# A change to a kernel

A Trainium2 kernel in Tile. Each change is traced through the code before it is run; then its result is given, and at the end why.

## The inputs

From the reference program:

~~~python
D_MODEL = 1024
BATCH = 1
SEQ = 256
DEPTH = 1
CHUNK = 64
Q_BLOCK = 128
EPS = 1e-6
MLA_HEADS = 8
MLA_NOPE = 64
MLA_ROPE = 32
MLA_QK = MLA_NOPE + MLA_ROPE
MLA_V = 64
MLA_Q_LORA = 384
MLA_KV_LORA = 256
ROPE_THETA = 10000.0
DIFF_HEADS = 4
DIFF_HEAD_DIM = 64
DIFF_V = 2 * DIFF_HEAD_DIM
REL_BUCKETS = 32
REL_MAX_DIST = 128
MIX_WIDTH = MLA_HEADS * MLA_V + DIFF_HEADS * DIFF_V
IN_WIDTHS = (MLA_Q_LORA, MLA_KV_LORA, MLA_ROPE,
             DIFF_HEADS * 2 * DIFF_HEAD_DIM, DIFF_HEADS * 2 * DIFF_HEAD_DIM, DIFF_HEADS * DIFF_V)
IN_WIDTH = sum(IN_WIDTHS)
IN_SPLITS = np.cumsum(IN_WIDTHS)[:-1].tolist()
N_GROUPS = 4
EXPERTS_PER_GROUP = 4
N_EXPERTS = N_GROUPS * EXPERTS_PER_GROUP
TOP_K = 2
D_EXPERT = 512
DEPTH_2 = 2
N_META = 16
CHUNK_2 = 128
PAD = CHUNK_2 - N_META
CONV_A_WIDTH = D_MODEL
CONV_A_K = 3
SSD_HEAD_DIM = 64
SSD_HEADS = D_MODEL // SSD_HEAD_DIM
SSD_INNER = SSD_HEADS * SSD_HEAD_DIM
SSD_GROUPS = 4
SSD_STATE = 128
SSD_CONV_K = 4
RET_HEADS = 4
def setup_inputs(seed=0):
    out = dict(first_inputs(seed))
    for name, value in second_inputs(seed + 1).items():
        if name != "x":
            out[name + "_2"] = value
    return out
def setup_inputs(seed=0):
    import zlib
    import numpy as np
    out = dict(_drawn_inputs(seed))
    spreads = {}
    factors = {'mla_cq_g': 8.0,
     'mla_ckv_g': 3.457,
     'mla_q_g': 7.144,
     'mla_k_g': 6.988,
     'diff_q_g': 4.896,
     'diff_k_g': 6.652,
     'b_rg': 22.204,
     'b_re': 45.457,
     'ssd_conv_b_2': 2.92,
     'ssd_norm_2': 31.898,
     'norm_ffn_post_2': 3.184,
     'diff_subln_g': 3.257,
     'norm_mix_post_2': 2.767}
    for name, (base, spread) in spreads.items():
        noise = np.random.default_rng([zlib.crc32(name.encode()), seed]).standard_normal(out[name].shape)
        drawn = base * np.exp(spread * noise) if base else spread * noise
        out[name] = __import__('jax').numpy.asarray(drawn.astype(out[name].dtype))
    for name, factor in factors.items():
        out[name] = (out[name] * factor).astype(out[name].dtype)
    return out
~~~

## The kernel

This version passes the check below. Parts that the changes do not touch are left out, as marked.

~~~python
import math
from contextlib import ExitStack
import numpy as np
import concourse.bass as bass
import concourse.bacc as bacc
import concourse.tile as tile
from concourse import mybir
from concourse._compat import with_exitstack
from concourse.bass_utils import run_bass_kernel_spmd as _run
F32 = mybir.dt.float32
F32R = mybir.dt.float32r
BF16 = mybir.dt.bfloat16
I32 = mybir.dt.int32
AF = mybir.ActivationFunctionType
ALU = mybir.AluOpType
AX = mybir.AxisListType
P = 128
D = 1024
KD = D // P
SEQ = 256
META = 16
T2 = SEQ + META
EPS = 1e-6
NEG = -1e30
NEXP = 16
DFF = 2816
KFF = DFF // P
def _chunks(w, per):
    k, f = w.shape
    kt, mt = k // P, f // P
    a = w.reshape(kt, P, mt // per, per, P).transpose(2, 1, 3, 0, 4)
    return np.ascontiguousarray(a).reshape(mt // per, P, per * kt * P)
def _rowsets(w, per):
    k, f = w.shape
    a = w.reshape(k // P // per, per, P, f).transpose(0, 2, 1, 3)
    return np.ascontiguousarray(a).reshape(k // P // per, P, per * f)
def _cols(v):
    return np.ascontiguousarray(v.reshape(-1, P).T)
ROPE4 = np.concatenate([np.arange(16), 16 + np.arange(16), 16 + np.arange(16), np.arange(16)])
QROWS = np.concatenate([np.arange(64), 64 + ROPE4])
QROWS2 = np.concatenate([64 + ROPE4, np.arange(64)])
KPE = np.concatenate([np.arange(32), np.arange(32), ROPE4[32:], ROPE4[32:]])
C1 = {}
C2 = {}
CC = {}
def _pack_cols(parts, index):
    at = 0
    out = []
    for name, a in parts:
        assert a.shape[0] == P and a.ndim == 2, name
        index[name] = (at, a.shape[1])
        at += a.shape[1]
        out.append(a)
    return np.ascontiguousarray(np.concatenate(out, axis=1))
def _rows(a, n=P):
    r = np.zeros((n, a.shape[1]), a.dtype)
    r[: a.shape[0]] = a
    return r
def _consts():
# ... lines 60 to 92 left out
    thrc = np.tile(np.array(thr, f32), 4)[:, None]
# ... lines 94 to 105 left out
    for h in range(4):
        lg = np.log(1.0 - 2.0 ** (-5.0 - h))
        c = np.arange(T2)
        full = np.where(c[None, :] >= p[:, None], np.exp(lg * np.maximum(c[None, :] - p[:, None], 0)), 0.0) / 16.0
        dec.append(full.astype(f32))
    m16 = _rows(np.where(np.arange(16)[None, :] < np.arange(16)[:, None], NEG, 0.0).astype(f32))
# ... lines 112 to 114 left out
def pack(i):
# ... lines 116 to 130 left out
    parts = c1 + [
# ... lines 132 to 135 left out
        ("kg", np.tile(kg[:64], 2)[:, None]), ("kpg", kg[64:][KPE][:, None]),
        ("dqg", np.tile(f["diff_q_g"][0], 2)[:, None]), ("dkg", np.tile(f["diff_k_g"][0], 2)[:, None]),
# ... lines 138 to 167 left out
    def mix(*ws):
        return np.stack([a.reshape(D, -1, P) for a in ws], axis=2).reshape(D, -1)
# ... lines 170 to 184 left out
        at = np.cumsum([0, D, D, D, D, 2 * D, 16, D, D, D, D, D, D, D, 4 * D])
        ab, ac, ax, z, xbc, _, rq, rk, rv, rg, sq, sk, sv, gt = [w[:, at[j]:at[j + 1]] for j in range(14)]
        o[f"sb{l}"] = _chunks(np.concatenate([sv, mix(sq, sk)], axis=1), 2)
        def heads(*ws):
            return np.concatenate([a.reshape(D, 4, -1) for a in ws], axis=2).reshape(D, -1)
# ... lines 190 to 202 left out
def kernel_body(ctx, tc, a, out, dbg=None):
    nc = tc.nc
    ET = mybir.EngineType
    PS = bass.MemoryType.PSUM
    const = ctx.enter_context(tc.tile_pool(name="const", bufs=1))
    wp = ctx.enter_context(tc.tile_pool(name="wp", bufs=3))
    sp = ctx.enter_context(tc.tile_pool(name="sp", bufs=3))
    hp = ctx.enter_context(tc.tile_pool(name="hp", bufs=1))
    mp = ctx.enter_context(tc.tile_pool(name="mp", bufs=1))
    act = nc.scalar.activation
    V = nc.vector
    def mm(o, l, r, start, stop):
        nc.tensor.matmul(o, l, r, start=start, stop=stop, skip_group_check=True)
    def stt(o, in0, s, in1, op0, op1):
        V.scalar_tensor_tensor(o, in0, s, in1, op0, op1)
    def show(name, ap):
        if dbg is not None and name in dbg:
            nc.sync.dma_start(dbg[name], ap)
    def hold(tag):
        return hp.tile([P, KD, T2], F32, name=tag, tag=tag)
    def raw_in(src, w=2048):
        raw = wp.tile([P, 2048], F32, name="raw", tag="raw")
        nc.sync.dma_start(raw[:, :w], src)
        return raw
    def split(s, n_el, pool=None):
        wh = (pool or sp).tile([P, 1024], F32R, name="wh", tag="wh")
        wl = (pool or sp).tile([P, 1024], F32R, name="wl", tag="wl")
        act(wh[:, :n_el], s, AF.Copy)
        V.tensor_sub(wl[:, :n_el], s, wh[:, :n_el].bitcast(F32))
        return wh, wl
    def wstream(src, kt, per, n):
        unit = max(1, 8 // kt)
        def units():
            for ci in range(n):
                raw = raw_in(src[ci], per * kt * P)
                for u in range(0, per, unit):
                    nu = min(unit, per - u)
                    n_el = nu * kt * P
                    yield nu, split(raw[:, u * kt * P:u * kt * P + n_el], n_el)
        def wk(w_, m):
            return lambda k: w_[:, (m * kt + k) * P:(m * kt + k + 1) * P]
# ... lines 244 to 246 left out
    def acc_fm(ps, wh, wl, kt, xh, xl, k0=0, start=True, stop=True, cols=None):
        c = cols or slice(0, P)
        for k in range(kt):
            mm(ps, wh(k)[:, c], xh[k0 + k], start and k == 0, False)
            mm(ps, wh(k)[:, c], xl[k0 + k], False, False)
        for k in range(kt):
            mm(ps, wl(k)[:, c], xh[k0 + k], False, stop and k == kt - 1)
# ... lines 254 to 268 left out
    ident = const.tile([P, P], F32, name="ident")
    nc.sync.dma_start(ident, a["ident"])
    ones = const.tile([P, P], F32, name="ones")
    nc.gpsimd.memset(ones, 1.0)
    nones = const.tile([P, P], F32, name="nones")
    nc.gpsimd.memset(nones, -1.0)
    eps = const.tile([P, 1], F32, name="eps")
    nc.gpsimd.memset(eps, EPS)
    identb = const.tile([P, P], BF16, name="identb")
    V.tensor_copy(identb, ident)
    def mk_hilo(pool, tag):
        def f(src, w):
            hi = pool.tile([P, T2], F32R, name=tag, tag=tag)[:, :w]
            lo = pool.tile([P, T2], F32R, name=tag, tag=tag)[:, :w]
            act(hi, src, AF.Copy)
            V.tensor_sub(lo, src, hi.bitcast(F32))
            return hi, lo
        return f
    def mk_rstd(scr):
        def f(ps, w, n, parts=P):
            r = scr(w, parts)
            act(r, ps, AF.Ln, scale=1.0 / n, bias=eps[:parts])
            act(r, r, AF.Exp, scale=-0.5)
            return r
        return f
    def sigm(scr, ps, w, eng=None):
        e = scr(w)
        act(e, ps, AF.Exp, scale=-1.0)
        (eng or V).tensor_scalar(e, e, 1e18, 1.0, ALU.min, ALU.add)
        act(e, e, AF.Ln)
        act(e, e, AF.Exp, scale=-1.0)
        return e
    mod = mp.tile([P, 48], F32, name="mod")
    cs = mp.tile([P, 8], F32, name="cs")
    cls = []
    for l in range(2):
        cl = mp.tile([P, a["cl"].shape[2]], F32, name=f"cl{l}")
        cls.append(cl)
    gate = mp.tile([P, 2, 16], F32, name="gate")
    sel = mp.tile([P, 2, 16], F32, name="sel")
    cnt = mp.tile([1, 1], I32, name="cnt")
    x1 = []
    moe = ExitStack()
    hm = moe.enter_context(tc.tile_pool(name="hm", bufs=1))
    def hbig(n):
        return hm.tile([P, 1024], F32R, name=f"hb{n}", tag=f"hb{n}")
    front = ExitStack()
    fp = front.enter_context(tc.tile_pool(name="fp", bufs=1))
    fs = front.enter_context(tc.tile_pool(name="fs", bufs=8))
    fw = front.enter_context(tc.tile_pool(name="fw", bufs=2))
    f2 = front.enter_context(tc.tile_pool(name="f2", bufs=4))
    ff = front.enter_context(tc.tile_pool(name="ff", bufs=6))
    fb = front.enter_context(tc.tile_pool(name="fb", bufs=4))
    fa = front.enter_context(tc.tile_pool(name="fa", bufs=2))
    pg = front.enter_context(tc.tile_pool(name="pg", bufs=2, space=PS))
    py = front.enter_context(tc.tile_pool(name="py", bufs=4, space=PS))
    pn = front.enter_context(tc.tile_pool(name="pn", bufs=1, space=PS))
    pb = front.enter_context(tc.tile_pool(name="pb", bufs=1, space=PS))
    def scr(w, parts=P):
        return fs.tile([P, 384], F32, name="s", tag="s")[:parts, :w]
    def fsc(w, parts=P):
        return ff.tile([P, SEQ], F32, name="f", tag="f")[:parts, :w]
    def keep(tag, w=SEQ, dt=F32):
        return fp.tile([P, w], dt, name=tag, tag=tag)
    def psg(w=512):
        return pg.tile([P, 512], F32, name="g", tag="g")[:, :w]
    def psy(w=512):
        return py.tile([P, 512], F32, name="y", tag="y")[:, :w]
    def psn(w=512):
        return pn.tile([P, 512], F32, name="n", tag="n")[:, :w]
    def psb(w=512):
        return pb.tile([P, 512], F32, name="b", tag="b")[:, :w]
    def khilo(tag, src, w=SEQ, big=None):
        t = keep(big or tag, 2 * w, F32R)
        hi, lo = t[:, :w], t[:, w:]
        act(hi, src, AF.Copy)
        V.tensor_sub(lo, src, hi.bitcast(F32))
        return hi, lo
    def sumsq(srcs, w, sc_, lhs=None):
        ps = psn(w)
        for n, s in enumerate(srcs):
            q = sc_(w)
            act(q, s, AF.Square)
            mm(ps, lhs if lhs is not None else ones, q, n == 0, n == len(srcs) - 1)
        return ps
    rstd_f = mk_rstd(fsc)
    rstd_s = mk_rstd(scr)
    ct, cv = mp.tile([P, 8], F32, name="ct"), mp.tile([P, 8], F32, name="cv")
# ... lines 357 to 361 left out
    half2 = fp.tile([P, 2, P], F32, name="half2")
# ... lines 363 to 365 left out
    onez = fp.tile([P, 15], F32, name="onez")
    nc.gpsimd.memset(onez, 0.0)
    nc.gpsimd.memset(onez[:, 7:8], 1.0)
    csz = fp.tile([P, KD, 15], F32, name="csz")
    nc.gpsimd.memset(csz, 0.0)
    V.tensor_copy(csz[:, :, 7], cs)
    def ada(group, eng):
        ps = psb(P)
        held = []
        for n, (ci, e) in enumerate(eng):
            if e is not None and group < 2:
                raw = raw_in(a["w_ada"][group * 4 + ci])
            else:
                raw = fw.tile([P, 2048], F32, name="araw", tag="araw")
                nc.sync.dma_start(raw, a["w_ada"][group * 4 + ci])
            rv = raw.rearrange("p (m k c) -> p m k c", m=2, k=KD)
            if e is not None:
                accu = fa.tile([P, 2, P], F32, name="accu", tag="accu")
# ... lines 384 to 406 left out
        rows = fp.tile([8, P], F32, name="rows", tag="rows")
        V.tensor_copy(rows, ps[:8])
        cp = psb(8)
        nc.tensor.transpose(cp, rows, ident[:8, :8])
        s = slice(group * 8, group * 8 + 8)
        V.tensor_tensor(mod[:, s], cp, k1("b_ada")[:, s], ALU.add)
        yield
    def chain(*gs):
        for g in gs:
            yield from g
    def take(g, n):
        for _ in range(n):
            next(g, None)
    def mcol(group):
        return mod[:, group * 8:group * 8 + 8]
    c1 = fp.tile([P, a["c1"].shape[1]], F32, name="c1")
    def k1(n):
        s, w = C1[n]
        return c1[:, s:s + w]
    G_ = nc.gpsimd
    late = ((0, G_), (1, None), (2, V), (3, None))
    adas = chain(ada(0, ((0, None), (1, V), (2, None), (3, V))), ada(1, ((0, None), (1, V), (2, None), (3, V))), *[ada(n, late) for n in range(2, 5)], ada(5, tuple((n, None) for n in range(4))))
    posi = fp.tile([P, 320], I32, name="posi")
    nc.scalar.dma_start(posi, a["pos"])
    nc.scalar.dma_start(c1, a["c1"])
    posf = fp.tile([P, 320], F32, name="posf")
    V.tensor_copy(posf, posi)
    take(adas, 3)
    xall = hold("h")
    nc.sync.dma_start(xall[:, :, META:], a["xT"])
    x = [xall[:, k, META:] for k in range(KD)]
    take(adas, 5)
    iota = const.tile([P, SEQ], F32, name="iota")
    nc.scalar.dma_start(iota, a["iota"])
    for l in range(2):
        nc.scalar.dma_start(cls[l], a["cl"][l])
    m_att = fp.tile([P, 384], BF16, name="m_att")
    nc.gpsimd.tensor_copy(m_att, k1("m_att"))
    sh1, sc1, g1, sh2, sc2, g2 = [mcol(n) for n in range(6)]
    colA = mp.tile([P, 16], F32, name="colA")
# ... lines 447 to 479 left out
    for r0, cc in ((64, slice(0, SEQ)), (0, slice(SEQ, 2 * SEQ))):
        act(csq[r0:r0 + 32, cc], csk[0:32], AF.Copy)
        act(csq[r0 + 32:r0 + 64, cc], csk[64:96], AF.Copy)
    dps = psb(4)
    mm(dps, k1("step")[:32], k1("relb")[:32], True, True)
    delta = mp.tile([P, 4], F32, name="delta")
    V.tensor_copy(delta, dps)
    dblk = mp.tile([P, 4, 4], F32, name="dblk")
    V.tensor_tensor(dblk, k1("kblk").unsqueeze(2).broadcast_to([P, 4, 4]), delta.unsqueeze(1).broadcast_to([P, 4, 4]), ALU.mult)
    dpart, dres = [], dblk.rearrange("p k h -> p (k h)")
    for n in range(3):
        d = mp.tile([P, 16], BF16, name=f"dp{n}")
        V.tensor_copy(d, dres)
        if n < 2:
            r = mp.tile([P, 16], F32, name=f"dr{n}")
# ... lines 495 to 497 left out
    thr = fp.tile([P, 64], F32, name="thr")
    V.tensor_scalar(thr, posf[:, SEQ:], k1("thr"), None, ALU.subtract)
    bias = fp.tile([P, 384, 4], F32, name="bias")
    def bias_gen():
        for qt, n in ((0, 0), (1, 0), (1, 1)):
            bps = psb().rearrange("p (k h) -> p k h", h=4)
            for g in range(32):
                gk = n * 32 + g
                sm = fb.tile([P, P], BF16, name="sm", tag="sm", bufs=8)
# ... lines 507 to 513 left out
            V.tensor_tensor(bias[:, o], bps, k1("m_att")[:, o].unsqueeze(2).broadcast_to([P, 128, 4]), ALU.add)
            yield
    biases = bias_gen()
    st = wstream(a["w_in"], KD, 2, 7)
    dvt = [keep(f"dv{j}", 512) for j in range(2)]
    dqs, dks = [], []
    def diff_proj():
        pss = [psy(), psy()]
        yield from tok_rows(pss, a["w_dv"], 4, hh, hl)
        for j in range(2):
            act(dvt[j], pss[j], AF.Copy)
        for m in range(4):
            for lst, col, nm in ((dqs, "dqg", "dq"), (dks, "dkg", "dk")):
                ps = psg(SEQ)
                acc_fm(ps, *next(st), KD, hh, hl)
                r = rstd_f(sumsq([ps], SEQ, fsc, k1("blk64")), SEQ, 64)
                t = keep(f"{nm}{m}")
                stt(t, ps, k1(col), r, ALU.mult, ALU.mult)
                lst.append(t)
                yield
    dproj = diff_proj()
    cqs, ckvs = [], []
    for m in range(5):
        ps = psg(SEQ)
        acc_fm(ps, *next(st), KD, hh, hl)
        t = keep(f"cqkv{m}")
        act(t, ps, AF.Copy)
        take(biases, 2)
        (cqs if m < 3 else ckvs).append(t)
    def normed(tag, ts, n, cols):
        r = rstd_f(sumsq(ts, SEQ, fsc), SEQ, n)
        hs, ls = [], []
        for k, t in enumerate(ts):
            u = fsc(SEQ)
            stt(u, t, cols[:, k:k + 1], r, ALU.mult, ALU.mult)
            hi, lo = khilo(f"{tag}{k}", u)
            hs.append(hi)
            ls.append(lo)
        return hs, ls
    ckh, ckl = normed("ckv", ckvs, 256, k1("ckv"))
    ps = psg(SEQ)
    acc_fm(ps, *next(st), KD, hh, hl)
    sqt = fsc(SEQ)
    act(sqt[:32], ps[:32], AF.Square)
    kps = psn(SEQ)
    mm(kps, ones[:32], sqt[:32], True, True)
    kss = keep("kss")
    act(kss, kps, AF.Copy)
    kp = fsc(SEQ)
    stt(kp, ps, k1("kpg"), csk, ALU.mult, ALU.mult)
    take(dproj, 1)
    take(biases, 2)
    yps = psn(SEQ)
    mm(yps, k1("ysum"), kp, True, True)
    ysb = keep("ysb")
    act(ysb, yps, AF.Copy)
    cqh, cql = normed("cq", cqs, 384, k1("cq"))
    def fs2():
        return f2.tile([P, 2, SEQ], F32, name="f2", tag="f2")
    st2 = wstream(a["w_uk"], 2, 4, 1)
    ks = []
    for m in range(4):
        ps = psg(SEQ)
        acc_fm(ps, *next(st2), 2, ckh, ckl)
        q = fsc(SEQ)
        act(q, ps, AF.Square)
        take(dproj, 1)
        sps = psn().rearrange("p (i t) -> p i t", i=2)
        for i in range(2):
            mm(sps[:, i], half2[:, i], q, i == 0, True)
        r = fs2()
        V.tensor_tensor(r, sps, kss.unsqueeze(1).broadcast_to([P, 2, SEQ]), ALU.add)
        act(r, r, AF.Ln, scale=1.0 / 96, bias=eps)
        act(r, r, AF.Exp, scale=-0.5)
        for i in range(2):
            nr, pr = slice(64 * i, 64 * i + 64), slice(64 - 64 * i, 128 - 64 * i)
            t = keep(f"cqkv{2 * m + i}")
            stt(t[nr], ps[nr], k1("kg")[nr], r[nr, i], ALU.mult, ALU.mult)
            V.tensor_tensor(t[pr], ysb[pr], r[pr, i], ALU.mult)
            ks.append(t)
        take(biases, 3)
    mvt = [keep(f"mv{j}", 512) for j in range(2)]
    pss = [psg(), psg()]
    for _ in tok_rows(pss, a["w_uv"], 2, ckh, ckl):
        pass
    for j in range(2):
        act(mvt[j], pss[j], AF.Copy)
    def softmax_rows(s, o, scale):
        mx = fb.tile([P, 8], F32, name="mx", tag="mx")
        cut = (slice(0, 128), slice(128, 384))
        for n, c in enumerate(cut):
            V.tensor_reduce(mx[:, n:n + 1], s[:, c], AX.X, ALU.max)
        V.tensor_scalar(mx[:, 2:4], mx[:, 0:2], -scale, None, ALU.mult)
        for n, c in enumerate(cut):
            act(o[:, c], s[:, c], AF.Exp, scale=scale, bias=mx[:, 2 + n:3 + n], accum_out=mx[:, 4 + n:5 + n])
        V.reciprocal(mx[:, 6:8], mx[:, 4:6])
        return [(c, mx[:, 6 + n:7 + n]) for n, c in enumerate(cut)]
    def pT_of(pm):
        ps = psy(384)
        for n in range(3):
            nc.tensor.transpose(ps[:, n * P:(n + 1) * P], pm[:, n * P:(n + 1) * P], ident)
        t = scr(384)
        act(t, ps, AF.Copy)
        return t
    cat_h, cat_l = [], []
    st2 = wstream(a["w_uq"], 3, 2, 4)
    qs = []
    def mla_q():
        ps = psg().rearrange("p (i t) -> p i t", i=2)
        for i in range(2):
            acc_fm(ps[:, i], *next(st2), 3, cqh, cql, start=i == 0)
        q = fs2()
        act(q, ps, AF.Square)
        sps = psn().rearrange("p (i t) -> p i t", i=2)
        for i in range(2):
            mm(sps[:, i], k1("o96b" if i else "o96"), q[:, i], i == 0, True)
        r = fs2()
        act(r, sps, AF.Ln, scale=1.0 / 96, bias=eps)
        act(r, r, AF.Exp, scale=-0.5)
        t = keep(f"qp{len(qs) // 2}", 2 * SEQ)
        tv = t.rearrange("p (i t) -> p i t", i=2)
        for i in range(2):
            stt(tv[:, i], ps[:, i], k1("qg")[:, i:i + 1], r[:, i], ALU.mult, ALU.mult)
        V.tensor_tensor(t, t, csq, ALU.mult)
        qs.extend([tv[:, 0], tv[:, 1]])
    def mla_a(h):
        s = psy(384)
        mm(s, identb, m_att, True, False)
        mm(s[:, 0:128], qs[h][:, 0:128], ks[h][:, 0:128], False, False)
        mm(s[:, 128:384], qs[h][:, 128:256], ks[h], False, True)
        pm = scr(384)
        return pm, softmax_rows(s, pm, 96 ** -0.5)
    ops = None
    mla_q()
    nxt = mla_a(0)
    for h in range(8):
        if h % 2 == 0 and h < 6:
            mla_q()
        pm, rds = nxt
        if h + 1 < 8:
            nxt = mla_a(h + 1)
        if h % 2:
            take(dproj, 1)
        else:
            take(adas, 1)
        take(dproj if h < 3 else adas, 1 if h < 7 else 0)
        for c, rd in rds:
            V.tensor_scalar(pm[:, c], pm[:, c], rd, None, ALU.mult)
        t = pT_of(pm)
        if h % 2 == 0:
            ops = psy(SEQ)
        o = ops[64 * (h % 2):64 * (h % 2) + 64]
        mm(o[:, 0:128], mvt[0][:, h * 64:h * 64 + 64], t[:, 0:128], True, True)
        mm(o[:, 128:256], mvt[0][:, h * 64:h * 64 + 64], t[:, 128:256], True, False)
        mm(o[:, 128:256], mvt[1][:, h * 64:h * 64 + 64], t[:, 256:384], False, True)
        if h % 2:
            f = scr(SEQ)
            act(f, ops, AF.Copy)
            hi, lo = khilo("om", f, big=("ckv0", "ckv1", "cq0", "cq1")[h // 2])
            cat_h.append(hi)
            cat_l.append(lo)
    take(dproj, 12)
    take(biases, 24)
    lq = mp.tile([64, 2], F32, name="lq")
    lm = k1("lam")[:64].rearrange("p (m n) -> p m n", n=2)
    V.tensor_tensor(lq, lm[:, :, 0], lm[:, :, 1], ALU.mult)
    lps = psn(2)
    mm(lps, ones[:64], lq, True, True)
    le = mp.tile([P, 2], F32, name="le")
    act(le, lps, AF.Exp)
    nlam = mp.tile([P, 1], F32, name="nlam")
    stt(nlam, le[:, 1:2], -(0.8 - 0.6), le[:, 0:1], ALU.add, ALU.subtract)
    def diff_a(h):
        pms = []
        for m in range(2):
            r_ = slice(64 * m, 64 * m + 64)
            s = psy(384)
            mm(s[:, 0:128], dqs[h][r_, 0:128], dks[h][r_, 0:128], True, True)
            mm(s[:, 128:384], dqs[h][r_, 128:256], dks[h][r_], True, True)
            u = scr(384)
            stt(u, s, 0.125, bias[:, :, h], ALU.mult, ALU.add)
            pm = scr(384)
            pms.append((pm, softmax_rows(u, pm, 1.0)))
        return pms
    nxt = diff_a(0)
    for h in range(4):
        (p0, r0), (p1_, r1) = nxt
        if h + 1 < 4:
            nxt = diff_a(h + 1)
        take(adas, 1)
        for n in range(2):
            c, rd = r1[n]
            V.tensor_scalar(p1_[:, c], p1_[:, c], rd, nlam, ALU.mult, ALU.mult)
            stt(p0[:, c], p0[:, c], r0[n][1], p1_[:, c], ALU.mult, ALU.add)
        t = pT_of(p0)
        o = psy(SEQ)
        vs = slice(h * P, h * P + P)
        mm(o[:, 0:128], dvt[0][:, vs], t[:, 0:128], True, True)
        mm(o[:, 128:256], dvt[0][:, vs], t[:, 128:256], True, False)
        mm(o[:, 128:256], dvt[1][:, vs], t[:, 256:384], False, True)
        take(adas, 1)
        r = rstd_s(sumsq([o], SEQ, scr), SEQ, P)
        f = scr(SEQ)
        stt(f, o, k1("subln"), r, ALU.mult, ALU.mult)
        act(f, f, AF.Copy, scale=0.8)
        hi, lo = khilo(f"od{h}", f, big=f"qp{h}")
        cat_h.append(hi)
        cat_l.append(lo)
    stt(colA[:, 8:], sc2, 1.0, k1("norm2"), ALU.add, ALU.mult)
    st = wstream(a["w_o"], KD, 2, 4)
    nps = psn(SEQ)
    xm = hold("m")
    for m in range(KD):
        ps = psg(SEQ)
        acc_fm(ps, *next(st), KD, cat_h, cat_l)
        t = xm[:, m, :SEQ]
        stt(t, ps, g1[:, m:m + 1], x[m], ALU.mult, ALU.add)
        q = scr(SEQ)
        act(q, t, AF.Square)
        mm(nps, ones, q, m == 0, m == KD - 1)
        x1.append(t)
        show(f"x1_{m}", t)
    rs = rstd_s(nps, SEQ, D)
    ht = [[hbig(2 * q + i).rearrange("p (j c) -> p j c", j=2) for i in range(2)] for q in range(2)]
    lg = psb(40).rearrange("p (j c) -> p j c", j=2)
    pre = [raw_in(a["w_moe"][0, c]) for c in range(3)]
    reg = ExitStack()
    reg.enter_context(tc.manual_schedule(engines={ET.PE, ET.DVE, ET.Activation}))
    take(adas, 1)
    for k in range(KD):
        t, u = scr(SEQ), x[k]
        stt(t, x1[k], colA[:, 8 + k:9 + k], rs, ALU.mult, ALU.mult)
        act(u, t, AF.Identity, bias=sh2[:, k:k + 1])
        for j in range(2):
            mm(lg[:, j], u[:, j * P:(j + 1) * P], k1("wr")[:, k * 20:(k + 1) * 20], k == 0 and j == 0, k == KD - 1)
    def ht_gen():
        for g in range(2):
            for j in range(2):
                ps = psy()
                for k in range(4):
                    nc.tensor.transpose(ps[:, k * P:(k + 1) * P], x[g * 4 + k][:, j * P:(j + 1) * P], ident)
                hi, lo = ht[0][g][:, j], ht[1][g][:, j]
                act(hi, ps, AF.Copy)
                V.tensor_sub(lo, ps, hi.bitcast(F32))
                yield
    hts = ht_gen()
    ready = {(0, n // 2, n % 2): split(pre[n // 2][:, n % 2 * 1024:n % 2 * 1024 + 1024], 1024) for n in range(3)}
    rt = mp.tile([P, 2, 20], F32, name="rt")
    V.tensor_tensor(rt, lg, k1("bias20").unsqueeze(1).broadcast_to([P, 2, 20]), ALU.add)
    w = mp.tile([P, 2, 96], F32, name="rw")
    f4 = k1("first4").unsqueeze(1)
    def b4(c):
        return c.unsqueeze(len(c.shape)).broadcast_to(list(c.shape) + [4])
    def top(src, mxc, oh, tmp, tm):
        f = f4 if len(src.shape) == 3 else f4.unsqueeze(1)
        yield V.tensor_reduce(mxc, src, AX.X, ALU.max)
        yield V.tensor_tensor(tmp, src, b4(mxc), ALU.is_equal)
        yield V.tensor_tensor(tmp, tmp, f.broadcast_to(list(src.shape)), ALU.mult)
        yield V.tensor_reduce(tm, tmp, AX.X, ALU.max)
        yield V.tensor_tensor(oh, tmp, b4(tm), ALU.is_equal)
    def grp(n):
        return w[:, :, n:n + 16].rearrange("p j (g e) -> p j g e", g=4)
    g4, e16 = rt[:, :, 0:4], rt[:, :, 4:20].rearrange("p j (g e) -> p j g e", g=4)
    gm, tm, gsum = w[:, :, 0], w[:, :, 1], w[:, :, 2]
    ohg, tmp, gex, te = [w[:, :, 4 + 4 * n:8 + 4 * n] for n in range(4)]
    oh1, e2, oh2, tq = [grp(20 + 16 * n) for n in range(4)]
    v1, v2 = [w[:, :, 84 + 4 * n:88 + 4 * n] for n in range(2)]
    cg, ce = top(g4, gm, ohg, tmp, tm), top(e16, v1, oh1, tq, te)
    for _ in cg:
        next(ce)
    take(hts, 1)
    take(adas, 1)
    V.tensor_tensor(gex, g4, b4(gm), ALU.subtract)
    act(gex, gex, AF.Exp)
    stt(e2, oh1, -3e38, e16, ALU.mult, ALU.add)
    take(hts, 1)
    take(adas, 1)
    ce = top(e2, v2, oh2, tq, te)
    take(ce, 2)
    V.tensor_reduce(gsum, gex, AX.X, ALU.add)
    take(ce, 3)
    both = e2
    V.tensor_tensor(both, oh1, oh2, ALU.add)
    V.tensor_tensor(v2, v2, v1, ALU.subtract)
    msk = mp.tile([P, 2, 16], F32, name="msk")
    V.tensor_tensor(msk.rearrange("p j (g e) -> p j g e", g=4), b4(ohg), both, ALU.mult)
    act(v2, v2, AF.Exp)
    take(hts, 2)
    pp = psb(48)
    mm(pp[:, 0:16], k1("stri"), msk[:, 0], True, True)
    mm(pp[:, 16:32], k1("stri"), msk[:, 1], True, False)
    mm(pp[:, 16:32], ones, msk[:, 0], False, True)
    mm(pp[:, 32:48], ones, msk[:, 0], True, False)
    mm(pp[:, 32:48], ones, msk[:, 1], False, True)
    stt(v1, v2, 1.0, gsum.unsqueeze(2).broadcast_to([P, 2, 4]), ALU.add, ALU.mult)
    V.reciprocal(v1, v1)
    V.tensor_tensor(v2, v2, v1, ALU.mult)
    V.tensor_tensor(oh1, oh1, b4(v1), ALU.mult)
    V.tensor_tensor(oh2, oh2, b4(v2), ALU.mult)
    V.tensor_tensor(oh1, oh1, oh2, ALU.add)
    V.tensor_tensor(gate.rearrange("p j (g e) -> p j g e", g=4), b4(ohg), oh1, ALU.mult)
    stt(sel, pp[:, 0:32].rearrange("p (j e) -> p j e", j=2), 1.0, msk, ALU.add, ALU.mult)
    V.tensor_scalar(sel, sel, -1.0, None, ALU.add)
    V.tensor_reduce(w[0:1, 0, 0:1], pp[0:1, 32:48], AX.X, ALU.max)
    routed = V.tensor_copy(cnt, w[0:1, 0, 0:1])
    take(adas, 1)
    reg.close()
    front.close()
    def experts(s0, pre, early):
        mo = ExitStack()
        q = "r" if s0 else "e"
        e1 = mo.enter_context(tc.tile_pool(name=q + "1", bufs=1 if s0 else 2))
        e2_ = mo.enter_context(tc.tile_pool(name=q + "2", bufs=2 if s0 else 3))
        wr_ = mo.enter_context(tc.tile_pool(name=q + "w", bufs=1 if s0 else 5))
        pyb = mo.enter_context(tc.tile_pool(name=q + "y", bufs=1, space=PS))
        pge = mo.enter_context(tc.tile_pool(name=q + "g", bufs=3, space=PS))
        pne = mo.enter_context(tc.tile_pool(name=q + "n", bufs=1, space=PS))
        def esc(w=512):
            return e2_.tile([P, 512], F32, name="es", tag="es")[:, :w]
        def peg():
            return pge.tile([P, 512], F32, name="g", tag="g")
        def pen():
            return pne.tile([P, 512], F32, name="n", tag="n")
        def chunk(e, c):
            if s0:
                raw = wr_.tile([P, 2048], F32, name="raw", tag="raw")
                nc.sync.dma_start(raw, a["w_moe"][e, c])
                return raw
            if pre:
                return pre.pop(0)
            return raw_in(a["w_moe"][e, c])
        yb = [pyb.tile([P, 2, SEQ], F32, name=f"yb{i}") for i in range(4)]
        def gather(p):
            G = e1.tile([P, 2, 2 * P], F32R, name="G", tag="G")
            for i in range(2):
                for j in range(2):
                    V.tensor_scalar(G[:, j, i * P:(i + 1) * P], iota[:, s0:s0 + P], sel[:, j, 2 * p + i:2 * p + i + 1], None, ALU.is_equal)
            xg = [e1.tile([P, KD, 2 * P], F32R, name=f"xg{q}", tag=f"xg{q}") for q in range(2)]
            for i in range(2):
                st = sts[2 * p + i]
                st["G"] = G[:, :, i * P:(i + 1) * P]
                st["xg"] = [t[:, :, i * P:(i + 1) * P] for t in xg]
            for q in range(2):
                for m in range(4):
                    ps = pen().rearrange("p (f s) -> p f s", f=2)
                    for f in range(2):
                        k = m * 2 + f
                        for j in range(2):
                            mm(ps[:, f], ht[q][k // 4][:, j, k % 4 * P:(k % 4 + 1) * P], G[:, j], f == 0 and j == 0, j == 1)
                    act(xg[q][:, m * 2:m * 2 + 2], ps, AF.Copy)
                    yield
        def place(e, st):
            G = st["G"]
            ps = pen()
            for j in range(2):
                nc.tensor.transpose(ps[:, j * P:(j + 1) * P], G[:, j].bitcast(F32), ident)
            for j in range(2):
                mm(ps[:, 256:257], G[:, j].bitcast(F32), gate[:, j, e:e + 1], j == 0, j == 1)
            GT = e1.tile([P, SEQ], F32R, name="GT", tag="GT", bufs=1 if s0 else 3)
            act(GT, ps[:, :SEQ], AF.Copy)
            gs = e1.tile([P, 1], F32, name="gs", tag="gs", bufs=1 if s0 else 3)
            V.tensor_copy(gs, ps[:, 256:257])
            st["GT"], st["gs"] = GT, gs
            yield
        def gemm(ps, e, c0, nch, lhs, side=None):
            n = nch * 4
            for c in range(nch):
                raw = chunk(e, c0 + c)
                for u in range(2):
                    wh, wl = early.pop((e, c0 + c, u), None) or split(raw[:, u * 1024:(u + 1) * 1024], 1024, wr_)
                    for i in range(2):
                        k = c * 4 + u * 2 + i
                        f = slice(i * 512, i * 512 + 512)
                        mm(ps, lhs[0][:, k], wh[:, f], k == 0, False)
                        mm(ps, lhs[0][:, k], wl[:, f], False, False)
                        mm(ps, lhs[1][:, k], wh[:, f], False, k == n - 1)
                    if side is not None:
                        next(side, None)
        def gate_up(e, st, side=None):
            g = peg()
            gemm(g, e, 0, 2, st["xg"], side)
            sg = sigm(esc, g, 512)
            V.tensor_tensor(sg, sg, g, ALU.mult)
            yield
            u = peg()
            gemm(u, e, 2, 2, st["xg"], st.get("side"))
            V.tensor_tensor(sg, sg, u, ALU.mult)
            st["sg"] = sg
            yield
        def het(e, st):
            yield
            ps = pen()
            for i in range(4):
                nc.tensor.transpose(ps[:, i * P:(i + 1) * P], st["sg"][:, i * P:(i + 1) * P], ident)
            st["het"] = [e1.tile([P, 4, P], F32R, name=f"het{q}", tag=f"het{q}") for q in range(2)]
            pv = ps.rearrange("p (k s) -> p k s", k=4)
            act(st["het"][0], pv, AF.Copy)
            V.tensor_sub(st["het"][1], pv, st["het"][0].bitcast(F32))
            yield
        def down(e, st, side):
            Y = [e1.tile([P, 1024], F32R, name=f"Y{q}", tag=f"Y{q}") for q in range(2)]
            for i in range(2):
                d = peg()
                gemm(d, e, 4 + i, 1, st["het"], side)
                f = slice(i * 512, i * 512 + 512)
                act(Y[0][:, f], d, AF.Copy, scale=st["gs"])
                stt(Y[1][:, f], d, st["gs"], Y[0][:, f].bitcast(F32), ALU.mult, ALU.subtract)
            st["Y"] = Y
        def scatter(e, st):
            for m in range(KD):
                for q in range(2):
                    mm(yb[m // 2][:, m % 2], st["Y"][q][:, m * P:(m + 1) * P], st["GT"], e == 0 and m % 2 == 0 and q == 0,
                       e == NEXP - 1 and q == 1)
                if m % 2:
                    yield
        def run(g):
            for _ in g:
                pass
        sts = [{} for _ in range(NEXP)]
        if s0:
            for e in range(NEXP):
                if e % 2 == 0:
                    run(gather(e // 2))
                run(place(e, sts[e]))
                run(gate_up(e, sts[e]))
                run(het(e, sts[e]))
                down(e, sts[e], None)
                run(scatter(e, sts[e]))
        else:
            def weave(*gs):
                for g in gs:
                    next(g, None)
                    yield
            run(gather(0))
            none = iter(())
            for e in range(NEXP + 1):
                here, prev = e < NEXP, e > 0
                th = het(e - 1, sts[e - 1]) if prev else none
                pl = place(e, sts[e]) if here else none
                w = weave(th, th, none, pl)
                if here:
                    gu = gate_up(e, sts[e], w)
                    next(gu)
                run(w)
                if e % 2 == 0:
                    ga_ = gather(e // 2 + 1) if e + 2 < NEXP else none
                if prev:
                    w = weave(none, ga_, none, ga_)
                    down(e - 1, sts[e - 1], w)
                    run(w)
                sc_ = scatter(e - 1, sts[e - 1]) if prev else none
                w = weave(sc_, ga_, sc_, ga_) if prev else weave(ga_, ga_, ga_, ga_)
                if here:
                    sts[e]["side"] = w
                    next(gu)
                run(w)
                if e % 2:
                    run(ga_)
                run(sc_)
        return yb, mo
    over = nc.values_load(cnt[0:1, 0:1], min_val=0, max_val=SEQ)
    with tc.If(over > P):
        yo, mo = experts(P, None, {})
        for k in range(KD):
            stt(x1[k], yo[k // 2][:, k % 2], g2[:, k:k + 1], x1[k], ALU.mult, ALU.add)
        mo.close()
    with tc.issue_after(routed.ins):
        yb, mo = experts(0, pre, ready)
    hs = []
    hx_ = hold("h")
    nc.scalar.dma_start(hx_[:, :, :META], a["metaT"])
    for k in range(KD):
        t = hx_[:, k]
        stt(t[:, META:], yb[k // 2][:, k % 2], g2[:, k:k + 1], x1[k], ALU.mult, ALU.add)
        hs.append(t)
        show(f"b1_{k}", t)
    mo.close()
    moe.close()
    gn = ctx.enter_context(tc.tile_pool(name="gn", bufs=16))
    ga = ctx.enter_context(tc.tile_pool(name="ga", bufs=24))
    gy = ctx.enter_context(tc.tile_pool(name="gy", bufs=32))
    NB_ = T2 - P
    bs = ctx.enter_context(tc.tile_pool(name="bs", bufs=8))
    bf = ctx.enter_context(tc.tile_pool(name="bf", bufs=6))
    vp = ctx.enter_context(tc.tile_pool(name="vp", bufs=2))
    xp = ctx.enter_context(tc.tile_pool(name="xp", bufs=2))
    c2p = ctx.enter_context(tc.tile_pool(name="c2p", bufs=1))
    pg2 = ctx.enter_context(tc.tile_pool(name="pg2", bufs=3, space=PS))
    py2 = ctx.enter_context(tc.tile_pool(name="py2", bufs=4, space=PS))
    pn2 = ctx.enter_context(tc.tile_pool(name="pn2", bufs=1, space=PS))
    def gen(w=T2):
        return ga.tile([P, T2], F32, name="a", tag="a")[:, :w]
    def scr(w, parts=P):
        return bs.tile([P, T2 + NB_], F32, name="s", tag="s")[:parts, :w]
    def fsc(w, parts=P):
        return bf.tile([P, T2], F32, name="f", tag="f")[:parts, :w]
    def psg(w=512):
        return pg2.tile([P, 512], F32, name="g", tag="g")[:, :w]
    def psy(w=512):
        return py2.tile([P, 512], F32, name="y", tag="y")[:, :w]
    def psn(w=512):
        return pn2.tile([P, 512], F32, name="n", tag="n")[:, :w]
# ... lines 1016 to 1020 left out
    def sumsq(srcs, w, sc_):
        ps = psn(w)
        for n, s in enumerate(srcs):
            q = sc_(w)
            act(q, s, AF.Square)
            mm(ps, ones, q, n == 0, n == len(srcs) - 1)
        return ps
    def sumsq2(srcs, w):
        qs_ = [scr(w) for _ in srcs]
        for q, s in zip(qs_, srcs):
            act(q, s, AF.Square)
        nc.gpsimd.tensor_tensor(qs_[0], qs_[0], qs_[1], ALU.add)
        ps = psn(w)
        mm(ps, ones, qs_[0], True, True)
        return ps
    c2 = c2p.tile([P, a["c2"].shape[1]], F32, name="c2")
    nc.scalar.dma_start(c2, a["c2"])
    def k2(n):
        s, w = CC[n]
        return c2[:, s:s + w]
    masks = {}
    for n in ("m_st", "m_ca", "m_c"):
        wd = a[n].shape[1]
        masks[n] = c2p.tile([P, wd], BF16, name=n)
# ... lines 1045 to 1047 left out
    KA, KB, KC = slice(0, P), slice(P, 2 * P), slice(2 * P, T2)
    NB = T2 - P
    selc = c2p.tile([48, 16], F32R, name="selc")
    act(selc, k2("selc")[:48], AF.Copy)
    def layer(l, hs):
        first = l == 0
        q0 = 0 if first else META
        TQ = T2 - q0
# ... lines 1056 to 1058 left out
        def kc(n, m=None):
            s, w = C2[n]
            return cl[:, s:s + w] if m is None else cl[:, s + m:s + m + 1]
        rs = rstd_s(sumsq(hs, T2, scr), T2, D)
        xh, xl, xt = [], [], {}
        with tc.manual_schedule(engines={ET.DVE}):
            for k in range(KD + 2):
                if k < KD:
                    xt[k] = scr(T2)
                    stt(xt[k], hs[k], kc("nmp", k), rs, ALU.mult, ALU.mult)
                    xh.append(gn.tile([P, T2], F32R, name="n", tag="n"))
                    act(xh[k], xt[k], AF.Copy)
                if k >= 2:
                    xl.append(gn.tile([P, T2], F32R, name="n", tag="n"))
# ... lines 1073 to 1075 left out
        def proj(st, w=T2, q=False):
            ps = psg(w)
            acc_fm(ps, *next(st), KD, xhq if q else xh, xlq if q else xl)
            return ps
        def softplus(z, w, parts=P):
            u = scr(w, parts)
            act(u, z, AF.Abs)
            act(u, u, AF.Exp, scale=-1.0)
            act(u, u, AF.Ln, bias=1.0)
            o = scr(w, parts)
            stt(o, z, 0.0, u, ALU.max, ALU.add)
            return o
# ... lines 1088 to 1091 left out
        def gated(n):
            last = n == 2
            yh, yl = [t[0] for t in ys[n]], [t[1] for t in ys[n]]
            for m in range(KD):
                pgt = proj(gst, TQ, True)
                sg = sigm(fsc, pgt, TQ)
                yield
                pu = psg(TQ)
                acc_fm(pu, *next(gst), KD, yh, yl)
                if n == 1:
# ... lines 1102 to 1110 left out
        wdh = mp.tile([P, KD * 16], F32R, name="wdh", tag="wdh")
        wdl = mp.tile([P, KD * 16], F32R, name="wdl", tag="wdl")
        act(wdh, kc("wdt"), AF.Copy)
        V.tensor_sub(wdl, kc("wdt"), wdh.bitcast(F32))
        ea = mp.tile([16, 1], F32, name="ea", tag="ea")
        act(ea, kc("alog")[:16], AF.Exp)
        tmS = mp.tile([P, 2, 2, 16], F32, name="tmS", tag="tmS")
        tm0 = mp.tile([16, 32], F32, name="tm0", tag="tm0")
        nac = mp.tile([P, 32], F32, name="nac", tag="nac")
        acs = mp.tile([48, T2], F32R, name="acs", tag="acs")
        M0 = mp.tile([16, 16, 16], F32, name="M0", tag="M0")
        nac0 = mp.tile([16, 16], F32, name="nac0", tag="nac0")
# ... lines 1123 to 1126 left out
        def ssd_pre():
            nc.gpsimd.memset(acs.bitcast(F32), 0.0)
            ps = psg(T2)
            acc_fm(ps[:16], lambda k: wdh[:, k * 16:(k + 1) * 16], lambda k: wdl[:, k * 16:(k + 1) * 16], KD, xh, xl, cols=slice(0, 16))
            dtr = scr(T2, 16)
# ... lines 1132 to 1173 left out
        def conv_silu(m):
            ps = proj(st1)
            u = fsc(T2)
            act(u, ps, AF.Identity, scale=kc("cw3", m), bias=kc("cb", m))
            for s in range(1, 4):
                stt(u[:, s:], ps[:, :T2 - s], kc(f"cw{3 - s}", m), u[:, s:], ALU.mult, ALU.add)
            sg = sigm(fsc, u, T2, nc.gpsimd)
            t = gen()
            nc.gpsimd.tensor_tensor(t, sg, u, ALU.mult)
            return t
        def gate_silu(st):
            ps = proj(st, TQ, True)
            t = gen(TQ)
            sg = sigm(fsc, ps, TQ)
            V.tensor_tensor(t, sg, ps, ALU.mult)
            return t
        ys[1] = []
        ssd = {}
        def ssd_proj(g):
            r = ssd[g] = []
            for m in (2 * g, 2 * g + 1, 8 + g, 12 + g):
                r.append(conv_silu(m))
                yield
            for j in range(2):
                r.append(gate_silu(st1))
                yield
        def hx(t):
            return t.rearrange("p (h e) -> p h e", h=4)
        def ssd_mix(g):
# ... lines 1203 to 1205 left out
            xd = xp.tile([P, 2, 256], F32, name="xd", tag="xd")
# ... lines 1207 to 1212 left out
            x0 = xp.tile([16, 256], F32, name="x0", tag="x0")
# ... lines 1214 to 1227 left out
            def decay(h):
                bb = psy(W2)
                mm(bb[:, :P - q0], identb, masks["m_ca"][:, q0:], True, False)
                mm(bb[:, TQ:TQ + P], identb, masks["m_ca"], False, False)
                lh = selc[:, h:h + 1].broadcast_to([48, P])
                mm(bb[:, :TQ], lh, acs[:, tq], False, False)
                mm(bb[:, TQ:], lh, acs[:, P:], False, True)
                M = scr(W2)
                act(M[:, :TQ], bb[:, :TQ], AF.Exp, bias=nac[:, h:h + 1])
                act(M[:, TQ:], bb[:, TQ:], AF.Exp, bias=nac[:, 16 + h:17 + h])
                V.tensor_tensor(M, M, cb, ALU.mult)
                Ms.append(M)
# ... lines 1240 to 1267 left out
        def weave(main, side):
            for _ in main:
                next(side, None)
            for _ in side:
                pass
# ... lines 1273 to 1294 left out
        sv = [vp.tile([P, 1024], F32, name="v", tag="v") for _ in range(2)]
        sv0 = mp.tile([P, 2, P], F32, name="sv0", tag="sv0")
        def evac3(g, s, ps):
            if s < 2:
                act(sv[s][:, g * 512:(g + 1) * 512], ps, AF.Copy)
            else:
                for j in range(4):
                    act(sv0[32 * j:32 * j + 16, g], ps[:, j * P:(j + 1) * P], AF.Copy)
        ys[3] = []
        sb = {}
        def sb_proj(g):
            r = sb[g] = []
            for h in range(4):
                ps = proj(st3, TQ, True)
                t = gen(TQ)
                act(t, ps, AF.Copy, scale=128 ** -0.5)
                yield
                ps = proj(st3)
                u = gen()
                act(u, ps, AF.Copy)
                r.append((t, u))
                yield
        def sb_mix(g):
            qk = sb.pop(g)
            zs, sps, ws = {}, {}, {}
            def scores(j):
                q, k = qk[j]
                z = zs[j] = psy(W2)
                mm(z[:, :P - q0], identb, masks["m_st"][:, q0:], True, False)
                mm(z[:, TQ:TQ + P], identb, masks["m_st"], False, False)
                mm(z[:, :TQ], k[:, KA], q, False, False)
                mm(z[:, TQ:], k[:, KB], q[:, oB:], False, False)
                sps[j] = softplus(z, W2)
            def suffix(j):
                z, sp_ = zs.pop(j), sps.pop(j)
                rj = slice(32 * j, 32 * j + 16)
                mm(z[:, TQ:], k2("uinc"), sp_[:, TQ:], False, False)
                mm(z[:, oB:TQ], nones, sp_[:, TQ:], False, False)
                mm(z[:, oC:TQ], nones[rj], sp0[rj], False, False)
                mm(z[:, TQ + P:], nones[rj], sp0[rj], False, False)
                mm(z[:, :TQ], k2("uinc"), sp_[:, :TQ], False, True)
                w = ws[j] = scr(W2)
                act(w, z, AF.Exp)
            def values(j):
                h, w = g * 4 + j, ws.pop(j)
                rj = slice(32 * j, 32 * j + 16)
                es_ = slice(h * P, (h + 1) * P)
                o = psy(TQ)
                mm(o, sv[0][:, es_], w[:, :TQ], True, False)
                mm(o[:, oB:], sv[1][:, es_], w[:, TQ:], False, False)
                mm(o[:, oC:], sv0[rj, g], w0[rj], False, True)
                t = scr(TQ)
                V.tensor_copy(t, o)
                show(f"yd{l}_{h}", t)
                ys[3].append(hilo_y(t, TQ))
# ... lines 1350 to 1353 left out
            sp0 = mp.tile([P, META], F32, name=f"sp0_{g}", tag=f"sp0_{g}")
            w0 = mp.tile([P, META], F32, name=f"w0_{g}", tag=f"w0_{g}")
# ... lines 1356 to 1377 left out
        rv = [vp.tile([P, 1024], F32, name="v", tag="v") for _ in range(2)]
        rv0 = c2p.tile([16, 1024], F32, name="rv0", tag="rv0")
        def evac2(g, s, ps):
            np_ = ps.shape[0]
            mu = mp.tile([P, 2], F32, name="mu", tag=f"mu{s}")
            V.tensor_reduce(mu[:np_], ps.rearrange("p (h e) -> p h e", h=2), AX.X, ALU.add)
            V.tensor_scalar(mu[:np_], mu[:np_], -1.0 / 256, None, ALU.mult)
            for j in range(2):
                r = 2 * g + j
                o = (rv[s] if s < 2 else rv0)[:, r * 256:(r + 1) * 256]
                act(o, ps[:, j * 256:(j + 1) * 256], AF.Identity, bias=mu[:np_, j:j + 1])
# ... lines 1389 to 1406 left out
        def ret_proj(r):
            rq = yield from rope(TQ, tq, True)
            rk = yield from rope(T2, slice(0, T2), False)
            gs = []
            for e in range(2):
                gs.append(gate_silu(st2))
                yield
            ret[r] = rq, rk, gs
# ... lines 1415 to 1507 left out
        def mixes():
            for m in range(KD):
                ps = psg(TQ)
                acc_fm(ps, *next(st), KD, mh, ml)
                yield ps
        fh, fl = [], []
        nf = psn(TQ)
        def feed(n, t):
            hi, lo = [gn.tile([P, T2], F32R, name="n", tag="n")[:, :TQ] for _ in range(2)]
            act(hi, t, AF.Copy, scale=kc("nfp", n))
            q = scr(TQ)
            act(q, t, AF.Square)
            mm(nf, ones, q, n == 0, n == KD - 1)
            yield
            stt(lo, t, kc("nfp", n), hi.bitcast(F32), ALU.mult, ALU.subtract)
            fh.append(hi)
            fl.append(lo)
# ... lines 1525 to 1530 left out
        for m in range(KFF):
            pgt = psg(TQ)
            acc_fm(pgt, *next(st), KD, fh, fl)
            g = fsc(TQ)
            V.tensor_tensor(g, pgt, rf, ALU.mult)
            sg = sigm(fsc, g, TQ)
            V.tensor_tensor(sg, sg, g, ALU.mult)
            pu = psg(TQ)
            acc_fm(pu, *next(st), KD, fh, fl)
            V.tensor_tensor(g, pu, rf, ALU.mult)
# ... lines 1541 to 1544 left out
        def ffn():
            for mp_ in range(4):
                pss = [psg(TQ), psg(TQ)]
                for n, (k0, k1_) in enumerate(((0, 8), (8, 16), (16, 22))):
                    st = wstream(a[f"fo{l}_{n}"][mp_:mp_ + 1], k1_ - k0, 2, 1)
                    for m in range(2):
                        acc_fm(pss[m], *next(st), k1_ - k0, ah, al, k0=k0, start=n == 0, stop=n == 2)
                yield pss[0]
                yield pss[1]
# ... lines 1554 to 1561 left out
def build(arrays, dbg=()):
    nc = bacc.Bacc("TRN2", target_bir_lowering=False, num_devices=1)
    a = {n: nc.dram_tensor(f"in_{n}_dram", list(v.shape), mybir.dt.from_np(v.dtype), kind="ExternalInput").ap()
         for n, v in arrays.items()}
    out = nc.dram_tensor("out_0_dram", [P, KD, SEQ], F32, kind="ExternalOutput").ap()
    d = {n: nc.dram_tensor(f"dbg_{n}", list(s), F32, kind="ExternalOutput").ap() for n, s in dict(dbg).items()}
    with tile.TileContext(nc) as tc:
        kernel_body(tc, a, out, d)
    if not nc.is_finalized():
        nc.finalize()
    return nc
def kernel(**inputs):
    arrays = pack(inputs)
    nc = build(arrays)
    r = _run(nc, [{f"in_{n}_dram": v for n, v in arrays.items()}], core_ids=[0])
    o = np.asarray(r.results[0]["out_0_dram"])
    return np.ascontiguousarray(o.transpose(2, 1, 0).reshape(1, SEQ, D))
~~~

## The check

Each version is built for the chip and then run in the instruction-level simulator with its race detector on. The run must end, and the outputs must be finite and agree with the reference within bounds. A version can fail by a data race, a semaphore race, a deadlock, NaN or inf, wrong values, a read of memory that it has not written, or a refusal by the build. The simulator fills memory that was never written with NaN and refuses most reads of bytes that still belong to an earlier tile. Tile gives a tile its slot at its first write; tiles of one tag take their slots in the order in which the code first writes them, while other ready work may be reordered; a deadlock over slots is found when the kernel is built. The race detector takes semaphore waits and drains, with what follows from them, as order. Queue order serves between TensorE's matmuls and transposes, except in the row-tile case below; on another engine it does not order a compute instruction's write after an earlier compute instruction's read, whatever the distance. It also counts as data races, when nothing orders them, two engines on one PSUM bank and 32-partition quadrant, reads included; two matmuls from different row tiles of one tiling mode into one bank and quadrant; and two Pool instructions in which different Q7 cores both read or both write the same 16 partitions, the cores being counted from each operand's start partition. A wait on an engine's compute instruction covers its earlier compute instructions. Most reads of SBUF or PSUM bytes last written under another tensor's name are refused, padding included.

## Change 1, to the kernel above

~~~diff
--- before.py
+++ after.py
@@ -711,7 +711,6 @@
         mm(o[:, 0:128], dvt[0][:, vs], t[:, 0:128], True, True)
         mm(o[:, 128:256], dvt[0][:, vs], t[:, 128:256], True, False)
         mm(o[:, 128:256], dvt[1][:, vs], t[:, 256:384], False, True)
-        take(adas, 1)
         r = rstd_s(sumsq([o], SEQ, scr), SEQ, P)
         f = scr(SEQ)
         stt(f, o, k1("subln"), r, ALU.mult, ALU.mult)
~~~

### Trace

1. The diff has one hunk. In the differential-head loop it drops `take(adas, 1)`, between the second PV matmul and `sumsq([o], SEQ, scr)`. Four resumptions of `adas` go, one per head. Each resumption may touch the `araw` slots of `fw`, `accu`, the single `b` slot of `pb` (PSUM, `bufs=1`), `rows`, and `mod`. Nothing is added.

2. Visible resumptions before the change: `take(adas, 3)` and `take(adas, 5)` give 8. In the MLA loop, h = 0, 2, 4, 6 give four, and `take(dproj if h < 3 else adas, 1 if h < 7 else 0)` gives four for h = 3, 4, 5, 6, reaching 16. The diff loop gave 2 × 4, reaching 24. The router region has four more: before `lg`, after the `cg` loop, after `stt(e2, ...)`, and just before `reg.close()`. After the change the diff loop gives 4, reaching 20 at its end, and the router takes reach 24.

3. How many resumptions does one group take? The body of `ada` is partly left out, so the yields inside its loop are not printed. The printed frame has four chunks per group and a closing `yield` after the write of `mod`. The consumers constrain it: 8 resumptions come just before `sh1, sc1, ...` and the `colA` work, and two groups of four fit that exactly. Then 16 closes groups 2 and 3, and 24 closes 4 and 5.

4. The single `b` slot tests that count. `dps = psb(4)`, `bias_gen`, `lg` and `pp` all share it with `ps = psb(P)` of `ada`. A group half accumulated at any of those places would hold the slot. Four per group leaves no group open at `dps`, which fits; five would leave group 1 open after 8, unless unseen takes in lines 447 to 479 close it. Bias steps taken before MLA are 10 + 2 + 12 = 24, which would likewise be three blocks of eight. Four is the reading that the printed code supports, though not proven.

5. Is `sc2` ready at `stt(colA[:, 8:], sc2, 1.0, ...)`? Group 4 ends at resumption 20, with head 3 of the diff loop. Its columns 32 to 39 of `mod` are written in time. `g1` (group 2) and `sh2` (group 3) were done by 16. On this count no unwritten read arises here. With five per group, `sc2` would need 25 and would be missing.

6. Is `g2` ready? Resumption 24 is the last router take, before `experts`. The columns 40 to 47 would be written in code order before `stt(x1[k], ..., g2[:, k:k + 1], ...)`. Thus the value is not lost, but group 5 has moved into the router region.

7. Follow group 5 there. Before the change all four router takes found an exhausted generator. Now the take ahead of the logits runs its first chunk. `ada(5, tuple((n, None) for n in range(4)))` gives every chunk to TensorE, so the chunk presumably writes `ps` at once; that line is left out. `ps` then owns the only `b` slot.

8. Next is `mm(lg[:, j], u[...], k1("wr")[...], k == 0 and j == 0, ...)`. `lg = psb(40)` was called earlier, but the slot is given at first write, here. It must wait for the release of `ps`, whose last reader is `V.tensor_copy(rows, ps[:8])`, reached only at resumption 24.

9. Can other work run ahead to release it? The region opens with `tc.manual_schedule(engines={ET.PE, ET.DVE, ET.Activation})`, so those engines keep code order. On DVE the copy to `rows` comes after `V.tensor_tensor(rt, lg, ...)`, which reads `lg`. On TensorE the remaining chunks of group 5 come after the `lg` matmuls. Hence `lg` waits for `ps`, `ps` waits for `rows`, and `rows` waits for `rt`, which waits for `lg`. That is a cycle over one slot.

10. `pp = psb(48)` also lies before the last take, so the slot would be needed a second time while `ps` is open; `cp = psb(8)` comes later still. A second slot does not exist: `pb` has `bufs=1`, and the other pools already hold 2 + 4 + 1 of the eight banks. The Trainium skill's PSUM page gives eight 2 KiB banks per partition, so all are in use.

11. The removed resumption takes no wait away: Tile derives order from accesses. `o`, `r` and `f` are unchanged, and `sumsq` uses tag `n`, not `b`.

12. Ranking: a slot deadlock at `lg`, found when the kernel is built, leads. An unwritten `mod` column would follow if a group took five resumptions; a pass would need unseen extra takes, or TensorE writes deferred to the group's last step. The forecast is a deadlock.

Verdict before the run: it deadlocks (chance of passing: 15 in 100).

### Result

The version deadlocked.

~~~text
DeadlockException: Deadlock detected!
Tile h_9722 (needed by I-9723, InstDMACopy from kernel.py::983) is waiting for a slot of tag 'h' (without tag= or offset=, a tile's tag is its name) of pool 'hp' (bufs=1); all of that tag's slots are held by h_195.
Tile araw_2896 (needed by I-2897, InstDMACopy from kernel.py::380) is waiting for a slot of tag 'araw' (without tag= or offset=, a tile's tag is its name) of pool 'fw' (bufs=2); all of that tag's slots are held by araw_2808, araw_2836.
Tile b_2708 (needed by I-2739, InstMatmult from kernel.py::215) is waiting for a slot of tag 'b' (without tag= or offset=, a tile's tag is its name) of pool 'pb' (bufs=1); all of that tag's slots are held by b_2717.
Tile raw_6547 (needed by I-6548, InstDMACopy from kernel.py::225) is waiting for a slot of tag 'raw' (without tag= or offset=, a tile's tag is its name) of pool 'wp' (bufs=3); all of that tag's slots are held by raw_2711, raw_2713, raw_6511.
If the tiles on a line above must be live at the same time, raise bufs= for their tag or give some of them another tag.
  line 1574, in kernel: nc = build(arrays)
  line 1567, in build: with tile.TileContext(nc) as tc:
~~~

## Trying a fix

Steps 7 to 9 found this cycle: b_2708, needed by matmul I-2739, is `lg`; b_2717 holds the only `b` slot as `ps` of group 5. The araw_2896 line is likely a later chunk of that group. The removed takes must be supplied before the manual region.

~~~diff
--- before.py
+++ after.py
@@ -733,4 +733,6 @@
         x1.append(t)
         show(f"x1_{m}", t)
+        if m % 2:
+            take(adas, 1)
     rs = rstd_s(nps, SEQ, D)
     ht = [[hbig(2 * q + i).rearrange("p (j c) -> p j c", j=2) for i in range(2)] for q in range(2)]
~~~

The diff loop ends at resumption 20, closing group 4. Odd `m` in the `w_o` loop adds four, so group 5 closes at 24 and frees `b` before `lg`; the router takes are again empty. This loop uses tags `g`, `n` and `s`, so no `b` tile competes, and no tile is added. The remaining risk is the count of four per group, which rests on left-out lines, though the message agrees with it. Chance of passing: 92 in 100.

The patched version passed the check.

The pass confirms that group 5 no longer holds `b` at `lg`; four steps per group stays a reading of left-out lines, and the patched version was not run on a chip. "must be supplied before the manual region" is too strong: keeping `lg` and `pp` off tag `b` would also break this cycle. "uses tags `g`, `n` and `s`" omits `raw`, `wh` and `wl`. The patch cures the fault by closing group 5 before the router region.

## Why change 1 failed

The deciding rule is the check's: a tile gets its slot at its first write, and pool `pb` has `bufs=1`. A group of `ada` must therefore not stay open where code in fixed engine order first writes another `b` tile and the group's release comes later. Before the change the diff loop brought the takes to 24, so by that count group 5 had finished before the region and its slot was free for `lg` and `pp`.

On a chip. The build stops while the instructions are being ordered, so no program exists and nothing reaches a chip.

The trace in hindsight. Step 9 held and decided the case. One detail of step 1 is wrong: the cut `take(adas, 1)` stood after the third PV matmul, not the second; nothing in the forecast rests on it.

Steps 3, 4 and 7 rested on unprinted lines of `ada`: four resumptions per group, and an early first write of `ps`. The result settles the second, since `ps` holds the slot while `lg` waits. It supports the first, as a group does open at the first router take, and so does the pass with four takes added in the `w_o` loop. Step 12's side doubt, an unwritten `mod` column at five per group, did not show in the patched version, which keeps the same 20 takes before `sc2` is used.

To carry over. When a step of an interleaved generator is removed, recount where each of its groups now opens and closes. If a group now spans a region with fixed engine order, check whether code there first writes another tile of a tag whose slots are all held until the group's release, here the single slot of `b`.
